# A change to a kernel

A Trainium2 kernel in Tile. Each change is traced through the code before it is run; then its result is given, and at the end why.

## The inputs

From the reference program:

~~~python
D_MODEL = 1024
BATCH = 1
SEQ = 512
DEPTH = 1
GRID_W = 64
CTX_LEN = 256
D_MIX = D_MODEL
RMS_EPS = 1e-6
A_WIDTH = D_MIX // 4
A_HEADS = 4
A_HD = A_WIDTH // A_HEADS
A_CONV = 4
LRU_C = 8.0
A_COLS = 2 * A_WIDTH
B_WIDTH = D_MIX // 4
B_HD = 64
B_HEADS = B_WIDTH // B_HD
DECAY_RANK = 64
ICLR_RANK = 64
GATE_RANK = 64
GN_EPS = 64e-5
B_COLS = 3 * B_WIDTH + DECAY_RANK + ICLR_RANK + GATE_RANK
B_SPLITS = (B_WIDTH, 2 * B_WIDTH, 3 * B_WIDTH, 3 * B_WIDTH + DECAY_RANK,
            3 * B_WIDTH + DECAY_RANK + ICLR_RANK)
C_WIDTH = D_MIX // 2
C_HD = 64
C_HEADS = C_WIDTH // C_HD
WIN_H = 8
WIN_W = 16
C_COLS = 3 * C_WIDTH
IN_COLS = A_COLS + B_COLS + C_COLS
N_EXPERTS = 32
TOP_K = 4
D_FF = D_MODEL
SWIGLU_ALPHA = 1.702
SWIGLU_LIMIT = 7.0
MOE_BLOCK = 128
kernel_name = 'hybrid_lru_rwkv7_natten_moe_dit'
~~~

The reference program's inputs, by name, type and shape:

~~~text
x: float32 [1, 512, 1024]
c: float32 [1, 1024]
ctx: float32 [1, 256, 1024]
c_ctx: float32 [1024]
ada_w: float32 [1, 1024, 6144]
ada_b: float32 [1, 6144]
norm_mix_g: float32 [1, 1024]
norm_ffn_g: float32 [1, 1024]
w_in: float32 [1, 1024, 3008]
w_out: float32 [1, 1024, 1024]
lru_conv_w: float32 [1, 2, 4, 256]
lru_conv_b: float32 [1, 2, 256]
lru_wr: float32 [1, 2, 4, 64, 64]
lru_br: float32 [1, 2, 256]
lru_wi: float32 [1, 2, 4, 64, 64]
lru_bi: float32 [1, 2, 256]
lru_lambda: float32 [1, 2, 256]
rwkv_mu: float32 [1, 2, 960]
rwkv_w0: float32 [1, 2, 256]
rwkv_w2: float32 [1, 2, 64, 256]
rwkv_a0: float32 [1, 2, 256]
rwkv_a2: float32 [1, 2, 64, 256]
rwkv_g2: float32 [1, 64, 256]
rwkv_kk: float32 [1, 256]
rwkv_ka: float32 [1, 256]
rwkv_rk: float32 [1, 4, 64]
rwkv_lnx_g: float32 [1, 256]
rwkv_lnx_b: float32 [1, 256]
na_rpb: float32 [1, 8, 15, 31]
router_w: float32 [1, 1024, 32]
router_b: float32 [1, 32]
moe_w_gu: float32 [1, 32, 1024, 2048]
moe_b_gu: float32 [1, 32, 2048]
moe_w_dn: float32 [1, 32, 1024, 1024]
moe_b_dn: float32 [1, 32, 1024]
final_g: float32 [1024]
~~~

## The kernel

This version passes the check below. Parts that the changes do not touch are left out, as marked.

~~~python
import contextlib
from contextlib import ExitStack
import numpy as np
import concourse.bass as bass
import concourse.tile as tile
from concourse import mybir
from concourse._compat import with_exitstack
from concourse.masks import make_identity
F32 = mybir.dt.float32
F32R = mybir.dt.float32r
BF16 = mybir.dt.bfloat16
I32 = mybir.dt.int32
# ... lines 13 to 16 left out
PSUM = bass.MemoryType.PSUM
DRAM = bass.MemoryType.DRAM
IOA = bass.IndirectOffsetOnAxis
D = 1024
N_TOK = 512
NCX = 256
NL = 512
T = NCX + NL
SEG = ((0, NCX), (NCX, T))
A0, B0, C0 = 0, 512, 1472
CEXP = float(np.exp(-0.5))
PRA = [('c', 8), ('cctx', 8), ('gmix', 8), ('ab', 16)]
PRB = [('convw', 16), ('convb', 4), ('br', 4), ('bi', 4), ('lam', 4), ('mu', 16),
       ('w0', 4), ('a0', 4), ('kk', 2), ('ka', 2), ('rk', 2), ('lnxg', 2), ('lnxb', 2)]
PO = {}
for _l in (PRA, PRB):
    _o = 0
    for _n, _c in _l:
        PO[_n] = _o
        _o += _c
    assert _o <= 128
def drive(gens):
    live = [[g, n, 0.0] for g, n in gens]
    while live:
        for item in list(live):
            item[2] += item[1]
            while item[2] >= 1:
                item[2] -= 1
                try:
                    next(item[0])
                except StopIteration:
                    live.remove(item)
                    break
def chain(a, b, n):
    yield from a
    for _ in range(n):
        next(b, None)
        yield
def idle(n):
# ... lines 56 to 62 stand in the diff
    def pool(self, c, **k):
        return c.enter_context(self.tc.tile_pool(**k))
    def loads(self, ctx, right):
        nc, I, ident = self.nc, self.I, self.ident
        V, S_, P_, G_ = nc.vector, nc.scalar, nc.tensor, nc.gpsimd
        self.mp = mp = self.pool(right, name="mp", bufs=1, side="right")
        self.p0 = p0 = ctx.enter_context(ExitStack())
        self.ps0 = ps0 = self.pool(p0, name="ps0", bufs=2, space=PSUM)
        xs = self.pool(p0, name="xs", bufs=1)
        row = lambda ap: ap.rearrange("(k p) -> k p", p=128)
        flat = lambda ap: ap.rearrange("d (t p) -> (d t) p", p=128)
        pra = xs.tile([128, 128], F32, name="pra")
        prb = xs.tile([128, 128], F32, name="prb")
        V.memset(pra, 0.0)
        V.memset(prb, 0.0)
        def prow(q, t, name, src):
            o = PO[name]
            q.dma_start(t[o:o + src.shape[0], :src.shape[1]], src)
        prow(nc.sync, pra, 'c', row(I['c'][0]))
        prow(nc.sync, pra, 'cctx', row(I['c_ctx']))
        prow(S_, pra, 'gmix', row(I['norm_mix_g'][0]))
        prow(S_, pra, 'ab', row(I['ada_b'][0][0:2048]))
        self.epsc = epsc = mp.tile([128, 2], F32, name="epsc")
        V.memset(epsc[:, 0:1], 1e-6)
        V.memset(epsc[:, 1:2], 64e-5)
        self.x_sb = x_sb = xs.tile([128, 6, D], F32, name="x_sb")
        for i, src in ((0, I['ctx'][0]), (2, I['x'][0][0:256]), (4, I['x'][0][256:512])):
            nc.sync.dma_start(x_sb[:, i:i + 2, :], src.rearrange("(i p) d -> p i d", p=128))
        self.xT = xs.tile([128, 8, T], F32, name="xT")
        self.ht = self.pool(p0, name="ht", bufs=2)
        self.ph = ctx.enter_context(ExitStack())
        self.hp = self.pool(self.ph, name="hp", bufs=1, side="right")
        self.wr = self.pool(self.ph, name="wr", bufs=2, side="right")
        self.psI = self.pool(self.ph, name="psI", bufs=4, space=PSUM, side="right")
# ... lines 97 to 109 left out
        self.dp = self.pool(ctx, name="mdram", bufs=1, space=DRAM)
    def late_loads(self):
        nc, I, prb = self.nc, self.I, self.prb
        G_ = nc.gpsimd
# ... lines 114 to 128 left out
        self.w2a2 = w2a2 = self.mq.tile([128, 2, 256], F32, name="w2a2")
# ... lines 130 to 132 left out
        self.g2 = self.mq.tile([64, 256], F32, name="g2")
        G_.dma_start(self.g2, I['rwkv_g2'][0])
    def constants(self):
        nc, ident, mp, xs = self.nc, self.ident, self.mp, self.xs
        V, G_ = nc.vector, nc.gpsimd
        onesf = xs.tile([128, 128], F32, name="onesf")
        V.memset(onesf, 1.0)
        self.hsel = hsel = self.mq.tile([128, 2], F32, name="hsel")
# ... lines 141 to 143 left out
        self.i2 = i2 = self.mq.tile([128, 64], F32, name="i2")
        V.tensor_copy(i2[0:64, :], ident[0:64, 0:64])
        V.tensor_copy(i2[64:128, :], ident[64:128, 64:128])
        self.onesbd = onesbd = self.mq.tile([128, 128], F32, name="onesbd")
# ... lines 148 to 165 left out
        def own(src, name):
            t = self.mq.tile([128, 64], F32, name=name)
# ... lines 168 to 173 left out
        self.m3 = m3 = self.mq.tile([128, 3, 64], F32, name="m3")
# ... lines 175 to 179 left out
        self.smask = smask = self.mq.tile([128, 256], F32, name="smask")
        G_.memset(smask, 1.0)
        G_.memset(smask.rearrange("p (c t) -> p c t", t=64)[:, :, 0:1], 0.0)
    def first_norm(self, ctx):
        nc, ident, mp, p0, x_sb, epsc = self.nc, self.ident, self.mp, self.p0, self.x_sb, self.epsc
        V, S_, P_, G_ = nc.vector, nc.scalar, nc.tensor, nc.gpsimd
        mm = P_.matmul
        bank = lambda nm: self.ps0.tile([128, 512], F32, tag="b", name=nm)
        pa = mp.tile([128, 40], F32, name="pa")
# ... lines 189 to 191 left out
        V.tensor_copy(pa, b[:, :40])
# ... lines 193 to 195 left out
        S_.activation(sg, pa[:, 0:16], AF.Sigmoid)
        V.tensor_tensor(cond[:, :, 0:2], pa[:, 0:16].rearrange("p (v k) -> p k v", v=2), sg.rearrange("p (v k) -> p k v", v=2), op=ALU.mult)
# ... lines 198 to 206 left out
        parts = ((0, NCX, (0, 1), 1), (NCX, T, (2, 3, 4, 5), 0))
# ... lines 208 to 217 left out
        self.hh = hh = self.hp.tile([128, 8, T], F32R, name="hh")
        self.hl = hl = self.hp.tile([128, 8, T], F32R, name="hl")
        self.ws0 = []
        for hf in range(2):
# ... lines 222 to 232 left out
            V.tensor_tensor(mc.rearrange("p (c h s) v -> p c h s v", c=2, h=2)[:, :, hf], b[:, :256].rearrange("p (s c v) -> p c s v", s=4, c=2)[:, :, :, 0:2],
                            pa[:, 24:40].rearrange("p (c h s) -> p c h s", c=2, h=2)[:, :, hf].unsqueeze(3).to_broadcast([128, 2, 4, 2]), op=ALU.add)
            sl = slice(8 + hf * 4, 12 + hf * 4)
            V.scalar_tensor_tensor(mc[:, sl, :], mc[:, sl, :], 1.0, pa[:, 16 + hf * 4:20 + hf * 4].unsqueeze(2).to_broadcast([128, 4, 2]), op0=ALU.add, op1=ALU.mult)
            for k in range(hf * 4, hf * 4 + 4):
                for a, e, tiles, v in parts:
                    S_.activation(hh[:, k, a:e], xT[:, k, a:e], AF.Identity, scale=mc[:, 8 + k, v:v + 1], bias=mc[:, k, v:v + 1])
                    V.tensor_scalar(xT[:, k, a:e], xT[:, k, a:e], mc[:, 8 + k, v:v + 1], mc[:, k, v:v + 1], op0=ALU.mult, op1=ALU.add)
                V.tensor_tensor(hl[:, k, :], xT[:, k, :], hh[:, k, :], op=ALU.subtract)
                if k < 2:
                    self.ws0.append(self.w_split(self.w_first, k))
        b = bank("b")
        P_.transpose(b[:, :128], self.prb, ident)
        V.tensor_copy(pb, b[:, :128])
        self.hb = hb = mp.tile([128, 16], F32, name="hb")
        self.hbo = {}
        for i, n_ in enumerate(('br', 'bi', 'w0', 'a0')):
            self.hbo[n_] = i * 4
            V.tensor_scalar(hb[:, i * 4:i * 4 + 4], pb[:, PO[n_]:PO[n_] + 4], 0.5, None, op0=ALU.mult)
        self.bias_table(self.xs)
        p0.close()
    def col(self, name, j=0):
        return self.pb[:, PO[name] + j:PO[name] + j + 1]
    def hcol(self, name, j):
        return self.hb[:, self.hbo[name] + j:self.hbo[name] + j + 1]
    def open_projection(self):
        self.sg = self.pool(self.ph, name="sg", bufs=2, side="right")
    def w_load(self, cols):
        nc = self.nc
        w_in = self.I['w_in'][0]
# ... lines 263 to 269 stand in the diff
        nc, wr = self.nc, self.wr
        h = wr.tile([128, 8, 128], F32R, tag="whi", name="whi")
        l = wr.tile([128, 8, 128], F32R, tag="wlo", name="wlo")
        sl = slice(q * 128, (q + 1) * 128)
        if scale is None:
            nc.scalar.copy(h, t[:, :, sl])
            nc.vector.tensor_tensor(l, t[:, :, sl], h, op=ALU.subtract)
        else:
            nc.scalar.activation(h, t[:, :, sl], AF.Copy, scale=scale)
            nc.vector.scalar_tensor_tensor(l, t[:, :, sl], scale, h, op0=ALU.mult, op1=ALU.subtract)
        return h, l
    def banks(self, ctxt):
        bl = self.psI.tile([128, 512], F32, tag="b", name="pl")
        return self.psI.tile([128, 512], F32, tag="b", name="pc") if ctxt else None, bl
    def project(self, w, banks, ks=range(8)):
        mm = self.nc.tensor.matmul
        h, l = w
        bc, bl = banks
        for k in ks:
            for wi, (wt, xs_) in enumerate(((h, (self.hh, self.hl)), (l, (self.hh,)))):
                for xi, xx in enumerate(xs_):
                    first = (k == 0 and wi == 0 and xi == 0)
                    last = (k == 7 and wi == 1)
                    mm(bl, wt[:, k, :], xx[:, k, NCX:T], start=first, stop=last)
                    if bc is not None:
                        mm(bc[:, :NCX], wt[:, k, :], xx[:, k, 0:NCX], start=first, stop=last)
    def projections(self, tasks):
        flat = []
# ... lines 298 to 323 left out
    def lru(self, pL, psL, xa, ga, yA):
        nc, mp = self.nc, self.mp
        V, S_, P_, G_ = nc.vector, nc.scalar, nc.tensor, nc.gpsimd
# ... lines 327 to 331 left out
        S_.activation(e_, e_, AF.Exp, scale=-1.0)
# ... lines 333 to 346 left out
        for ct in range(2):
            qs = pL.tile([128, 2, T], F32, tag="qs", name="qs")
            aa, hx = [], []
            for d in range(2):
                dc = d * 2 + ct
                xc = pL.tile([128, T], F32, tag="xc", name="xc")
# ... lines 353 to 362 left out
                for g_, pn in ((0, 'br'), (1, 'bi')):
                    t = pL.tile([128, T], F32, tag=f"g{g_}{d if g_ == 0 else ''}", name="gt")
# ... lines 365 to 369 left out
                th = pL.tile([128, T], F32, tag="th", name="th")
# ... lines 371 to 373 left out
                sq = pL.tile([128, T], F32, tag="sq", name="sq")
                S_.activation(sq, gt[0], AF.Square)
                V.scalar_tensor_tensor(qs[:, d, :], sq, 1.0, th, op0=ALU.add, op1=ALU.mult)
                h = pL.tile([128, T], F32, tag=f"hx{d}", name="hx")
# ... lines 378 to 383 left out
            for d in range(2):
# ... lines 385 to 389 left out
                else:
                    V.tensor_tensor_scan(out=hsc[:, 0:NCX][:, ::-1], data0=y[:, 0:NCX][:, ::-1], data1=u[:, 0:NCX][:, ::-1], initial=0.0, op0=ALU.mult, op1=ALU.add)
                    V.tensor_tensor_scan(out=hsc[:, NCX:T][:, ::-1], data0=y[:, NCX:T][:, ::-1], data1=u[:, NCX:T][:, ::-1], initial=hsc[:, 0:1], op0=ALU.mult, op1=ALU.add)
# ... lines 393 to 395 left out
            z = pL.tile([128, T], F32, tag="xc", name="z")[:, :NL]
# ... lines 397 to 401 left out
            V.tensor_tensor(hs[0][:, NCX:T], hs[0][:, NCX:T], hs[1][:, NCX:T], op=ALU.add)
            V.scalar_tensor_tensor(yA[:, ct, :], z, 0.5, hs[0][:, NCX:T], op0=ALU.mult, op1=ALU.mult)
            yield
    def keys(self, tp, psE):
        nc, mp = self.nc, self.mp
        V, S_, P_, G_ = nc.vector, nc.scalar, nc.tensor, nc.gpsimd
# ... lines 408 to 410 left out
        for ct in range(2):
            kk = self.kn[:, ct, :]
            V.tensor_scalar(kk, self.kx[:, ct, :], self.col('kk', ct), None, op0=ALU.mult)
            sq = tp.tile([128, T], F32, tag="st", name="sq")
            S_.activation(sq, kk, AF.Square)
            b = psE.tile([128, 512], F32, tag="b", name="n2")
            for i in range(6):
                mm(b[:, i * 2:i * 2 + 2], sq[:, i * 128:(i + 1) * 128], self.hsel, start=True, stop=True)
# ... lines 419 to 422 left out
            nb = tp.tile([128, T], F32, tag="st", name="nb")
# ... lines 424 to 436 left out
    def early(self, g, ep, psE, res):
        nc = self.nc
        V, S_, P_, G_ = nc.vector, nc.scalar, nc.tensor, nc.gpsimd
# ... lines 440 to 445 left out
        def one(d):
            XA = ep.tile([128, 2, 2, 128], F32, tag="XA", name="XA", bufs=4)
            BK = ep.tile([128, 2, 3, 128], F32, tag="BK", name="BK", bufs=4)
            PC = ep.tile([128, 2, 2], F32, tag="PC", name="PC", bufs=4)
            ba = ep.tile([128, 4, 64], F32, tag="ba", name="ba", bufs=4)
            if not lat:
                lo, hi = (g * 128, g * 128 + 128) if d == 0 else (NCX - g * 128 - 128, NCX - g * 128)
            else:
                q = (g - 2) * 128
                lo, hi = (NCX + q, NCX + q + 128) if d == 0 else (T - q - 128, T - q)
# ... lines 456 to 463 left out
            for b, dst, pn in zip(bs, (sgm, ag), ('w0', 'a0')):
                for ct in range(2):
                    bv = b[:, ct * 128:(ct + 1) * 128]
                    bv = bv[:, ::-1] if d else bv
                    S_.activation(dst[:, ct, :], bv, AF.Tanh, scale=0.5, bias=self.hcol(pn, d * 2 + ct))
            yield
            V.tensor_scalar(sgm, sgm, 1.0, None, op0=ALU.add)
            Sc = ep.tile([128, 2, 128], F32, tag="Sc", name="Sc")
            V.tensor_tensor_scan(out=Sc.rearrange("p e t -> p (e t)"), data0=self.smask, data1=sgm.rearrange("p e t -> p (e t)"), initial=0.0, op0=ALU.mult, op1=ALU.add)
            Pt = ep.tile([128, 2, 2, 65], F32, tag="Pt", name="Pt", bufs=2)
            G_.memset(Pt[:, :, :, 0:1], 1.0)
            S_.activation(Pt[:, :, :, 1:65], c64(Sc), AF.Exp, scale=-0.5 * CEXP)
            iP = ep.tile([128, 2, 128], F32, tag="iP", name="iP", bufs=2)
            S_.activation(iP, Sc, AF.Exp, scale=0.5 * CEXP)
            yield
            G_.tensor_copy(PC, Pt[:, :, :, 64])
            V.tensor_tensor(c64(XA[:, :, 0, :]), c64(tv(self.kn)), Pt[:, :, :, 0:64], op=ALU.mult)
            V.scalar_tensor_tensor(sgm, ag, 1.0, tv(self.kn), op0=ALU.add, op1=ALU.mult)
            V.scalar_tensor_tensor(BK[:, :, 0, :], sgm, -0.5, iP, op0=ALU.mult, op1=ALU.mult)
            yield
            bs = [psE.tile([128, 512], F32, tag="b", name="ba") for _ in range(2)]
            for ct in range(2):
                for c in range(2):
                    cs = slice(c * 64, (c + 1) * 64)
                    for h, b in enumerate(bs):
                        r = slice(h * 64, (h + 1) * 64)
                        mm(b[cs, ct * 64:(ct + 1) * 64], BK[r, ct, 0, cs], XA[r, ct, 0, cs], start=True, stop=True)
            for h, b in enumerate(bs):
# ... lines 492 to 498 stand in the diff
                V.tensor_scalar(ag[:, ct, :], ag[:, ct, :], self.kah[:, ct:ct + 1], self.ka1[:, ct:ct + 1], op0=ALU.mult, op1=ALU.add)
            V.tensor_tensor(ag, ag, tv(self.kx), op=ALU.mult)
            V.tensor_tensor(BK[:, :, 1, :], ag, iP, op=ALU.mult)
            if lat:
                kv = rev(self.KS[:, :, lo - NCX:hi - NCX])
                if g < 4:
                    S_.copy(kv, ag)
                else:
                    V.tensor_tensor(kv, kv, ag, op=ALU.add)
                V.tensor_tensor(c64(XA[:, :, 1, :]), c64(tv(self.rx, NCX)), Pt[:, :, :, 1:65], op=ALU.mult)
            res[(g, d)] = dict(XA=XA, BK=BK, PC=PC, ba=ba)
            yield
        a, b_ = one(0), one(1)
        next(a)
        yield
        for _ in range(3):
            next(a)
            next(b_)
            yield
        next(b_)
        nc.sync.dma_start(P, bass.AP(tensor=bad.tensor, offset=bad.offset, ap=[[16 * 65, 64], [64, 16], [1, 16]]))
        next(a)
        yield
        next(b_)
        yield
        for _ in range(WAITP):
            yield
# ... lines 526 to 538 left out
        for d in range(2):
            nc.sync.dma_start(md[d].rearrange("w b f -> b w f"), M[d * 32:(d + 1) * 32].rearrange("b w t j -> b w (t j)"))
            CX = ep.tile([128, 2, 4, 16], F32, tag="CX", name="CX", bufs=4)
            src = bass.AP(tensor=md.tensor, offset=md[d].offset, ap=[[16, 128], [2048, 8], [1, 16]])
# ... lines 543 to 545 left out
    def late(self, g, d, lp, psR, u, st):
        nc, ident = self.nc, self.ident
        V, S_, P_, G_ = nc.vector, nc.scalar, nc.tensor, nc.gpsimd
        mm = P_.matmul
        lat = g >= 2
        XA, BK, PC, ba, CX = u['XA'], u['BK'], u['PC'], u['ba'], u['CX']
# ... lines 552 to 561 left out
        def mask(j, msk):
            G_.tensor_tensor(AM[:, j], ba, msk.unsqueeze(1).to_broadcast([128, 4, 64]), op=ALU.mult)
        def blocks(w, dst):
            G_.tensor_tensor(dst.rearrange("p u (q t) -> p u q t", t=16), CX[:, w].unsqueeze(2).to_broadcast([128, 4, 4, 16]),
# ... lines 566 to 572 left out
        for ct in range(2):
# ... lines 574 to 585 left out
        for ct in range(2):
# ... lines 587 to 624 left out
        for hu, ct, h in units:
# ... lines 626 to 635 left out
        for ct in range(2):
# ... lines 637 to 683 left out
    def finish(self, fp, psR, yB):
        nc, ident = self.nc, self.ident
        V, S_, P_, G_ = nc.vector, nc.scalar, nc.tensor, nc.gpsimd
# ... lines 687 to 693 left out
        for ct in range(2):
# ... lines 695 to 709 left out
        S_.activation(var, var, AF.Sqrt, scale=1.0 / 64, bias=self.epsc[:, 1:2])
# ... lines 711 to 713 left out
        for ct in range(2):
# ... lines 715 to 719 left out
            V.tensor_tensor(q, b, self.vx[:, ct, NCX:T], op=ALU.mult)
# ... lines 721 to 740 left out
        nc.gpsimd.dma_start(rq, self.I['na_rpb'][0].rearrange("h a b -> h (a b)"))
        nc.gpsimd.tensor_copy(rr, rq[:, ::-1])
        nc.gpsimd.dma_start(rpd[16:16 + 3720].rearrange("(h a) -> h a", h=8), rr)
    def masks(self, p):
        nc = self.nc
        V, G_ = nc.vector, nc.gpsimd
        cl = p.tile([128, 1], F32, name="cl")
        cli = p.tile([128, 1], I32, name="cli")
        G_.iota(cl, [[0, 1]], base=0, channel_multiplier=1, allow_small_or_imprecise_dtypes=True)
        V.tensor_copy(cli, cl)
        V.tensor_scalar(cli, cli, 15, None, op0=ALU.bitwise_and)
        V.tensor_copy(cl, cli)
        kc = p.tile([128, 32], F32, name="kc")
        G_.iota(kc, [[1, 32]], base=0, channel_multiplier=0, allow_small_or_imprecise_dtypes=True)
        st = p.tile([128, 1], F32, name="wst")
        dd = p.tile([128, 32], F32, name="wdd")
        self.MK = MK = p.tile([128, 3, 32], F32, name="MK")
        for kind in range(3):
            if kind == 0:
                V.tensor_scalar(st, cl, -8.0, 0.0, op0=ALU.add, op1=ALU.max)
            elif kind == 1:
                V.tensor_copy(st, cl)
            else:
                V.tensor_scalar(st, cl, 8.0, 16.0, op0=ALU.add, op1=ALU.min)
            ge = MK[:, kind, :]
            V.tensor_scalar(dd, kc, st[:, 0:1], None, op0=ALU.subtract)
            V.tensor_scalar(ge, dd, 0.0, None, op0=ALU.is_ge)
# ... lines 768 to 774 stand in the diff
        rpd = self.rpd
# ... lines 776 to 793 stand in the diff
            BM = W['BM', h] = p.tile([128, 3, 256], F32, tag="BM", name="BM")
            for kd_, rel in enumerate((0, -8, -16)):
                o = 264 - (rel + 16)
                sv = bass.AP(tensor=RB.tensor, offset=RB[:, h % 2, o:o + 1].offset, ap=[RB.ap[0], [-8, 4], [-31, 8], [-1, 8]])
                G_.tensor_tensor(BM[:, kd_, :].rearrange("p (a r c) -> p a r c", a=4, r=8), sv,
                                 self.MK[:, kd_, :].rearrange("p (a c) -> p a c", a=4).unsqueeze(2).to_broadcast([128, 4, 8, 8]), op=ALU.add)
        def scores(i):
            h, j = i // 4, i % 4
            hr = slice((h % 2) * 64, (h % 2) * 64 + 64)
            b = psA.tile([128, 512], F32, tag="s", name="s")
            qv = QT[:, h % 2, j * 128:(j + 1) * 128]
            for o, a in ((0, NCX + koff[j]), (256, 0)):
                mm(b[:, o:o + 256], qv, KT[:, h % 2, a:a + 256], start=True, stop=False)
                mm(b[:, o:o + 256], qv[hr], KT[hr, 2, a:a + 256], start=False, stop=True)
            mx = p.tile([128, 8], F32, tag="mx", name="mx")
            pe = p.tile([128, 512], F32, tag="pe", name="pe")
            sw = pe[:, 0:256]
            V.tensor_tensor(sw, b[:, 0:256], W['BM', h][:, kind[j], :], op=ALU.add)
            V.tensor_reduce(mx[:, 0:1], sw, axis=AX.X, op=ALU.max)
            V.tensor_reduce(mx[:, 1:2], b[:, 256:512], axis=AX.X, op=ALU.max)
            V.tensor_scalar(mx[:, 2:3], mx[:, 0:1], mx[:, 1:2], -1.0, op0=ALU.max, op1=ALU.mult)
            S_.activation(sw, sw, AF.Exp, bias=mx[:, 2:3], accum_out=mx[:, 3:4])
            S_.activation(pe[:, 256:512], b[:, 256:512], AF.Exp, bias=mx[:, 2:3], accum_out=mx[:, 4:5])
            W[('pe', i)] = pe, mx
        def norm(i):
            pe, mx = W[('pe', i)]
            V.tensor_tensor(mx[:, 5:6], mx[:, 3:4], mx[:, 4:5], op=ALU.add)
            V.reciprocal(mx[:, 5:6], mx[:, 5:6])
            V.tensor_scalar(pe, pe, mx[:, 5:6], None, op0=ALU.mult)
        def turn(i):
            pe, mx = W.pop(('pe', i))
            b = psA.tile([128, 512], F32, tag="t", name="t")
            for t in range(4):
                P_.transpose(b[:, t * 128:(t + 1) * 128], pe[:, t * 128:(t + 1) * 128], ident)
            pT = p.tile([128, 512], F32, tag="pT", name="pT")
            S_.copy(pT, b)
            W[('pT', i)] = pT
        def values(i):
            h, j = i // 4, i % 4
            ct = h // 2
            pT = W.pop(('pT', i))
            if h % 2 == 0 and j == 0:
                W['o'] = psA.tile([128, 512], F32, tag="o", name="o")
            hs = slice((h % 2) * 64, (h % 2) * 64 + 64)
            vt = vtiles[j] + (0, 1)
            for t in range(4):
                mm(W['o'][hs, j * 128:(j + 1) * 128], VT[:, h % 2, vt[t]], pT[:, t * 128:(t + 1) * 128], start=(t == 0), stop=(t == 3))
            if h % 2 == 1 and j == 3:
                S_.copy(yC[:, ct, :].rearrange("p (r g c) -> p g r c", g=4, c=16), W['o'].rearrange("p (g r c) -> p g r c", g=4, c=16))
        with self.tc.high_priority(offset=300):
            load(0)
            table(0)
        yield
        load_v(0)
        yield
        load(1)
        load_v(1)
        yield
# ... lines 852 to 866 stand in the diff
            if i < 32:
                norm(i)
            if i <= 32:
                yield
    def heads(self, ctx, right, yA, yB, yC, ex):
# ... lines 872 to 877 stand in the diff
        sA = ctx.enter_context(ExitStack())
        q1 = self.pool(sA, name="q1", bufs=1)
        self.wa = q1.tile([128, T], F32, name="wa")
        self.gl = q1.tile([64, NL], F32, name="glo")
        self.kx, self.vx, self.kn = (q1.tile([128, 2, T], F32, name=n) for n in ("kx", "vx", "kn"))
        self.rx, self.KS = (q1.tile([128, 2, NL], F32, name=n) for n in ("rx", "KS"))
        sg = self.sg
        sE = ctx.enter_context(ExitStack())
        sL = ctx.enter_context(ExitStack())
        pL = self.pool(sL, name="pL", bufs=1)
        psL = self.pool(sL, name="psL", bufs=2, space=PSUM)
        I = self.I
        self.bd = bd = pL.tile([128, 2, 2, 2, 128], F32, name="bd")
        G_.memset(bd, 0.0)
        for g_, nm in enumerate(('lru_wr', 'lru_wi')):
            for d in range(2):
                for h in range(2):
                    G_.dma_start(bd[h * 64:(h + 1) * 64, d, g_, :, h * 64:(h + 1) * 64],
                                 I[nm][0][d].rearrange("(t h) i j -> h i t j", h=2)[h])
        xa = [pL.tile([128, T], F32, name=f"xa{q}") for q in range(2)]
        ga = [pL.tile([128, NL], F32, name=f"ga{q}") for q in range(2)]
        def use_xa(q):
            def f(bc, bl):
                S_.copy(xa[q][:, 0:NCX], bc[:, :NCX])
                S_.copy(xa[q][:, NCX:T], bl)
            return True, f
        def use_ga(q):
            return False, lambda bc, bl: S_.copy(ga[q], bl)
        mu = self.pb[:, PO['mu']:PO['mu'] + 16]
        c0t = self.mp.tile([128, 8], F32, name="c0t")
        V.tensor_tensor(c0t, mu[:, 0:8], mu[:, 8:16], op=ALU.add)
        V.tensor_scalar(c0t, c0t, -1.0, 1.0, op0=ALU.mult, op1=ALU.add)
        def shift(out, bnk, j, a, n, P=128):
            S_.activation(out[:P, a:a + n], bnk[:P, :n], AF.Copy, scale=c0t[:P, j:j + 1])
            V.scalar_tensor_tensor(out[:P, a + 1:a + n], bnk[:P, 0:n - 1], mu[:P, j:j + 1], out[:P, a + 1:a + n], op0=ALU.mult, op1=ALU.add)
            V.scalar_tensor_tensor(out[:P, a:a + n - 1], bnk[:P, 1:n], mu[:P, 8 + j:9 + j], out[:P, a:a + n - 1], op0=ALU.mult, op1=ALU.add)
        def use_b(j, t, ctxt=True, P=128):
            def f(bc, bl):
                if ctxt:
                    shift(t, bc, j, 0, NCX, P)
                    shift(t, bl, j, NCX, NL, P)
                else:
                    shift(t, bl, j, 0, NL, P)
# ... lines 921 to 929 stand in the diff
                q, blk = self.qd[ct], 64 * 512
                for w, o_, st_ in ((0, 0, 3), (1, 1, 1)):
                    nc.sync.dma_start(bass.AP(tensor=q.tensor, offset=q.offset + o_ * blk, ap=[[st_ * blk, 2], [512, 64], [1, 512]]), t[:, w, 0:NL].bitcast(F32))
            return False, f, 0.125
        def kv(bc, bl):
            t = sg.tile([128, T], F32, tag="st", name="st")
            S_.copy(t[:, 0:NCX], bc[:, :NCX])
            o, i = grid(t[:, NCX:T], bl, 8)
            S_.copy(o, i)
# ... lines 939 to 945 stand in the diff
                V.tensor_tensor(t[:, 1, 0:NCX], bc[:, :NCX], t[:, 0, 0:NCX], op=ALU.subtract)
                V.tensor_tensor(lo, i, o, op=ALU.subtract)
                nc.sync.dma_start(self.kd[ct].rearrange("w p t -> p w t"), t.bitcast(F32))
            return True, f
        def turn_v(ct, t):
            vt = sg.tile([128, 2, 9, 64], F32, tag="vt", name="vt", bufs=1)
            at = [0, 128] + [NCX + 128 * e for e in range(4)] + [NCX + 64 + 128 * e for e in range(3)]
            for i0, n in ((0, 4), (4, 4), (8, 1)):
                b = self.psI.tile([128, 512], F32, tag="b", name="vT")
                for i in range(n):
                    P_.transpose(b[:, i * 128:(i + 1) * 128], t[:, at[i0 + i]:at[i0 + i] + 128], self.ident)
                V.tensor_copy(vt[:, :, i0:i0 + n, :], b[:, :n * 128].rearrange("p (i h c) -> p h i c", i=n, h=2))
            for h in range(2):
                nc.sync.dma_start(self.vd[ct * 2 + h].rearrange("p (a c) -> p a c", a=9), vt[:, h])
        def use_v(ct):
            def f(bc, bl):
                t = kv(bc, bl)
                self.rest.append(lambda: turn_v(ct, t))
            return True, f
        tasks = [([(A0, 256)], [use_xa(0), use_xa(1)]),
                 ([(A0 + 256, 256)], [use_ga(0), use_ga(1)]),
                 ([(B0 + 256, 256)], [use_b(2, self.kx[:, 0]), use_b(3, self.kx[:, 1])]),
                 ([(B0 + 768, 192), (C0, 64)], [use_b(6, self.wa), use_b(7, self.gl, False, 64)]),
                 ([(B0 + 512, 256)], [use_b(4, self.vx[:, 0]), use_b(5, self.vx[:, 1])]),
                 ([(B0, 256)], [use_b(0, self.rx[:, 0], False), use_b(1, self.rx[:, 1], False)])]
        for p_ in range(2):
            tasks.append(([(C0 + 1024 + p_ * 256, 256)], [use_v(p_ * 2), use_v(p_ * 2 + 1)]))
# ... lines 973 to 983 left out
            for _ in range(3):
                if next(lru, 'end') == 'end':
                    done = True
                    break
            if not done:
                next(proj)
                np_ += 1
        self.np_ = np_
        sL.close()
        psE = psR = self.pool(sA, name="psE", bufs=4, space=PSUM)
        while np_ < 10:
            next(proj)
            np_ += 1
        ep = self.pool(sE, name="ep", bufs=1)
        self.sq = self.pool(self.ph, name="sq", bufs=1, side="right")
        res = {}
        def begin():
            yield from self.keys(sg, psE)
            yield from self.early(0, ep, psE, res)
        beg, ear = begin(), self.early(1, ep, psE, res)
        drive([(proj, 1), (chain(beg, ear, 4), 2)])
        self.ph.close()
        l1 = self.pool(sE, name="l1", bufs=1)
        self.YD = yB
        sts = []
        for d in range(2):
            st = dict(n=0, S=[l1.tile([128, 2, 64], F32, name=f"S{d}{i}") for i in range(2)], G=[l1.tile([128, 2, 64], F32, name=f"G{d}{i}") for i in range(2)])
# ... lines 1011 to 1026 stand in the diff
                live = [self.late(g, d, lp, psR, res.pop((g, d)), sts[d]) for d in range(2)] + [nxt]
                while live:
                    for x in list(live):
                        if next(x, 'end') == 'end':
                            live.remove(x)
                        else:
                            yield
        mod = self.modulations(aw2, psM, ex)
# ... lines 1035 to 1048 stand in the diff
        wo = {}
        def load(p, c_, hf):
            wo[c_, hf] = p.tile([128, 4, 512], F32, name=f"wo{c_}{hf}")
            nc.sync.dma_start(wo[c_, hf], wv[c_, hf])
        load(self.pool(right, name="wa", bufs=1, side="right"), 1, 0)
        psO = self.pool(right, name="psO", bufs=4, space=PSUM, side="right")
        sP.close()
        wb = self.pool(right, name="wb", bufs=1, side="right")
        load(wb, 0, 0)
        self.out = ych, wo, psO, [psO.tile([128, 512], F32, tag="o", name="o") for _ in range(4)]
        banks = self.out[3]
        def ahead():
            for k in (4, 5, 6, 7, 0, 1):
                for i in range(4):
                    P_.matmul(banks[i], ych[k][:, i * 128:(i + 1) * 128], wo[k // 4, 0][:, k % 4], start=(k == 4), stop=False)
                    yield
        drive([(self.finish(self.pool(sP, name="fp", bufs=1), psR, yB), 1), (ahead(), 4)])
        for c_ in range(2):
            load(wb, c_, 1)
        sP.close()
        sE.close()
        sA.close()
    def modulations(self, p, ps, ex):
        nc, I = self.nc, self.I
        V, G_ = nc.vector, nc.gpsimd
        mr = self.mr
        G_.memset(mr, 0.0)
        nc.gpsimd.dma_start(mr[0:128:32, 0:2, :], I['ada_b'][0][2048:6144].rearrange("(r j f) -> j r f", r=2, j=4))
# ... lines 1077 to 1093 left out
        yield from ex.biases(lambda: p.tile([128, 1024], F32, tag="aw", name="aw"))
    def output(self, right, yA, yB, yC, ex, ep):
        nc, I, ident = self.nc, self.I, self.ident
        V, S_, P_, G_ = nc.vector, nc.scalar, nc.tensor, nc.gpsimd
        mm = P_.matmul
        ych, wo, psO, banks = self.out
        op_ = self.pool(right, name="op", bufs=1, side="right")
        ps = self.pool(right, name="psT", bufs=2, space=PSUM, side="right")
        mods = [op_.tile([128, D], F32, name=f"mod{m}") for m in (2, 3, 4)] + [ex.mod5b]
# ... lines 1103 to 1105 left out
        ex.open_router(right, ep)
# ... lines 1107 to 1109 left out
        self.wl = {s: ex.load_w(s - NR) for s in SEQ_POS[:NS]}
# ... lines 1111 to 1170 left out
                ex.logits(xT, lgs[i - 1], range(4, 8))
                choose(i - 1)
                finish(i - 1)
            turn(xms[i], 0)
            lgs.append(bank())
            product(b, i, 1, range(5, 7), 0)
            ex.logits(xT, lgs[i], range(4))
            product(b, i, 1, range(7, 8), -1)
            residual(b, i, 1)
            scaled(i, 1)
            if i == 3:
                turn(xms[3], 1)
                ex.logits(xT, lgs[3], range(4, 8))
            nc.scalar.dma_start(ex.acc[i * 128:(i + 1) * 128], x[i])
            square(i, 1)
            scale(i)
        choose(3)
        finish(3)
        scr = x[0]
        ex.route(ep, lambda nm: psO.tile([128, 512], F32, tag="o", name=nm), lambda nm: ps.tile([128, 512], F32, tag="t", name=nm),
                 scr[:, :256].bitcast(BF16).rearrange("p (a b) -> p a b", a=4), scr[:, 512:].rearrange("p (a b c) -> p a b c", a=4, b=4), x[1])
NE = 32
FF = 1024
NS = 1
NR = NE - NS
NI = 64
CAPS = [192, 192, 160] + [128] * 4 + [96] * 9 + [64] * 13 + [32] * 2 + [128] * NS
# ... lines 1198 to 1204 stand in the diff
    r = PARTS.get(CAPS[s], (CAPS[s],))
    return [(n, sum(r[:i])) for i, n in enumerate(r)]
def tiles(n):
    return 1 if n > 64 else 128 // n
COLS = {}
for _T in (1, 2, 4):
    for _s in range(NE):
        for _x, (_n, _b) in enumerate(parts_of(_s)):
            if tiles(_n) == _T:
                COLS[_s, _x] = len(COLS)
NCOL = len(COLS)
OVER = 128 * NCOL
def span(T_):
    c = [COLS[s, x] for s in range(NE) for x, (n, b) in enumerate(parts_of(s)) if tiles(n) == T_]
    return min(c), max(c) + 1
class Experts:
    def __init__(self, tc, I, ident):
        self.tc, self.I, self.ident, self.nc = tc, I, ident, tc.nc
        self.w_gu, self.b_gu, self.w_dn, self.b_dn = (I[n][0] for n in ('moe_w_gu', 'moe_b_gu', 'moe_w_dn', 'moe_b_dn'))
    def constants(self, cp, zp, dp):
        nc = self.nc
        V, G_ = nc.vector, nc.gpsimd
        self.iota = cp.tile([128, NE], F32, name="iota")
        G_.iota(self.iota, [[1, NE]], base=0, channel_multiplier=0, allow_small_or_imprecise_dtypes=True)
        pf = cp.tile([128, 1], F32, name="pf")
        G_.iota(pf, [[0, 1]], base=0, channel_multiplier=1, allow_small_or_imprecise_dtypes=True)
        self.tok = cp.tile([128, 4], F32, name="tokid")
        G_.iota(self.tok, [[128, 4]], base=0, channel_multiplier=1, allow_small_or_imprecise_dtypes=True)
        self.pe = cp.tile([128, 1], F32, name="pe")
        iota1 = zp.tile([128, 128], F32, name="iota1")
        G_.iota(iota1, [[1, 128]], base=1, channel_multiplier=0, allow_small_or_imprecise_dtypes=True)
        self.pat = cp.tile([128, 128], BF16, name="iota128")
        V.tensor_copy(self.pat, iota1)
        self.second = n = CAPS[SEQ_POS[1]]
# ... lines 1239 to 1249 left out
        G_.affine_select(self.ub, self.onesb, pattern=[[1, 128]], compare_op=ALU.is_gt, fill=0.0, base=0, channel_multiplier=-1)
# ... lines 1251 to 1294 left out
    def open_ring(self, c):
        self.pools, self.turn = [(c.enter_context(self.tc.tile_pool(name="m_w", bufs=WA)), WA)], 0
        self.gp = c.enter_context(self.tc.tile_pool(name="m_g", bufs=1))
    def widen_ring(self, c):
        self.pools.append((c.enter_context(self.tc.tile_pool(name="m_w2", bufs=WB - WA)), WB - WA))
# ... lines 1300 to 1302 left out
    def load_w(self, e, after=None, last=False):
        nc = self.nc
        fixed = isinstance(e, int)
        wg = self.w_gu[e] if fixed else self.w_gu[bass.ds(e, 1)].rearrange("o d f -> (o d) f")
        wd = self.w_dn[e] if fixed else self.w_dn[bass.ds(e, 1)].rearrange("o d f -> (o d) f")
# ... lines 1308 to 1329 left out
        S_, G_ = nc.scalar, nc.gpsimd
# ... lines 1331 to 1353 left out
    def open_router(self, c, ep):
        nc = self.nc
        G_ = nc.gpsimd
# ... lines 1357 to 1364 left out
        tp = self.tp = c.enter_context(self.tc.tile_pool(name="m_r", bufs=1, side="right"))
# ... lines 1366 to 1392 left out
    def route(self, ep, bank, bank2, scr, od, more):
        nc, tc, tp = self.nc, self.tc, self.tp
        V, S_, P_, G_ = nc.vector, nc.scalar, nc.tensor, nc.gpsimd
# ... lines 1396 to 1414 left out
        V.scalar_tensor_tensor(key, cnt, float(NE), self.desc, op0=ALU.mult, op1=ALU.add)
# ... lines 1416 to 1443 left out
        V.tensor_scalar(one, iota[:, :NE], self.order[:, SEQ_POS[1]:SEQ_POS[1] + 1], None, op0=ALU.is_equal)
# ... lines 1445 to 1525 left out
        G_ = nc.gpsimd
# ... lines 1527 to 1563 left out
    def open_groups(self, c):
        pool = lambda **k: c.enter_context(self.tc.tile_pool(**k))
        self.sl = pool(name="m_l", bufs=1)
        self.sp = pool(name="m_s", bufs=1)
        self.pa = pool(name="m_pa", bufs=6, space=PSUM)
# ... lines 1569 to 1638 left out
    def group(self, subs, wts, pick, X):
        nc, sp, pt, ident, mod5b, b3 = self.nc, self.sp, self.pt, self.ident, self.mod5b, self.b3
        V, mm = nc.vector, nc.tensor.matmul
        bank = lambda nm: self.pa.tile([128, 512], F32, tag="b", name=nm)
# ... lines 1643 to 1762 left out
    def run(self, wl, ep):
        nc, tc = self.nc, self.tc
        s0 = SEQ_POS[0]
        X = self.turned([(128, None, None, None)], [self.rows])
        banks = lambda i, second: sum((2 if n > 64 else 1) if second else 4 // tiles(n) for n, b in parts_of(SEQ_POS[i]))
        e = None
        subs2, R = self.groups_of(SEQ_POS[1]), [self.rows2]
        ordered = ExitStack()
        ordered.enter_context(tc.manual_schedule(engines={mybir.EngineType.PE}))
# ... lines 1772 to 1775 left out
        for i, s in enumerate(SEQ_POS):
            more = i + 1 < NE
            if more:
                s2 = SEQ_POS[i + 1]
# ... lines 1780 to 1784 left out
            if more:
                X = self.turned(subs, R)
                if i + 2 < NE:
                    subs2 = self.groups_of(SEQ_POS[i + 2])
# ... lines 1789 to 1804 left out
        ordered.close()
# ... lines 1806 to 1808 left out
        with tc.If(n_over > 0), tc.tile_pool(name="m_x", bufs=1) as xp:
# ... lines 1810 to 1827 left out
            with tc.For_i(0, n_over, 1) as i:
                e = nc.sync.value_load(iti[0:1, bass.ds(i, 1)], min_val=0, max_val=NE - 1)
                wts = self.load_w(e)
                ec = xp.tile([128, 2], F32, name="xec")
                nc.sync.dma_start(ec[:, 0:1], self.xe[bass.ds(i, 1)].to_broadcast([128, 1]))
                V.tensor_tensor(ec[:, 1:2], ec[:, 0:1], self.pe, op=ALU.is_equal)
                tb = xp.tile([128, 2], F32, name="xtb")
                for h in range(2):
                    nc.sync.dma_start(tb[h * 64:(h + 1) * 64], self.tab[OVER:].rearrange("(b p) v -> b p v", p=64)[bass.ds(i, 1)].rearrange("o p v -> (o p) v"))
# ... lines 1837 to 1841 left out
_INS = ['x', 'c', 'ctx', 'c_ctx', 'ada_w', 'ada_b', 'norm_mix_g', 'norm_ffn_g', 'w_in', 'w_out',
# ... lines 1843 to 1848 left out
def tile_block(ctx: ExitStack, tc: tile.TileContext, I, out: bass.AP):
    nc = tc.nc
    V, S_, G_ = nc.vector, nc.scalar, nc.gpsimd
    pool = lambda c, **k: c.enter_context(tc.tile_pool(**k))
    cp = pool(ctx, name="cp", bufs=1)
    dp = pool(ctx, name="dp", bufs=1, space=DRAM)
# ... lines 1855 to 1858 left out
    right = ctx.enter_context(ExitStack())
    yp = pool(right, name="yp", bufs=1, side="right")
    yA = yp.tile([128, 2, NL], F32, name="yA")
    yB = yp.tile([128, 2, NL], F32, name="yB")
    yC = yp.tile([128, 4, NL], F32, name="yC")
    left = ctx.enter_context(ExitStack())
    m.mq = pool(left, name="mq", bufs=1)
    with tc.tile_pool(name="zp", bufs=1) as zp:
        m.loads(ctx, right)
# ... lines 1868 to 1870 left out
        m.first_norm(ctx)
    with ExitStack() as mx:
        m.heads(mx, right, yA, yB, yC, ex)
    left.close()
    ep = pool(ctx, name="m_one", bufs=1)
    ex.mod5b = ep.tile([128, D], F32, name="mod5b")
    with ExitStack() as mo:
        ex.open_ring(mo)
        m.output(right, yA, yB, yC, ex, ep)
        right.close()
        ex.open_groups(mo)
        ex.widen_ring(mo)
        ex.run(m.wl, ep)
    fp = pool(ctx, name="fin", bufs=1)
# ... lines 1885 to 1894 left out
        S_.activation(o, t, AF.Square, accum_out=st[:, a:a + 1])
# ... lines 1896 to 1899 left out
def kernel(**inputs):
# ... lines 1901 to 1903 left out
    from concourse import mybir as _mybir
    from concourse.bass_utils import run_bass_kernel_spmd as _run
# ... lines 1906 to 1916 left out
~~~

## The check

Each version is built for the chip and then run in the instruction-level simulator with its race detector on. The run must end, and the outputs must be finite and agree with the reference within bounds. A version can fail by a data race, a semaphore race, a deadlock, NaN or inf, wrong values, a read of memory that it has not written, or a refusal by the build. The simulator fills memory that was never written with NaN and refuses most reads of bytes that still belong to an earlier tile. Tile gives a tile its slot at its first write; tiles of one tag take their slots in the order in which the code first writes them, while other ready work may be reordered; a deadlock over slots is found when the kernel is built.

## Change 1, to the kernel above

~~~diff
--- before.py
+++ after.py
@@ -56,7 +56,7 @@
     for _ in range(n):
         yield
 WAITP = 2
-ATT0 = 8
+ATT0 = 4
 class Mixer:
     def __init__(self, tc, I, ident):
         self.tc, self.I, self.ident, self.nc = tc, I, ident, tc.nc
@@ -263,7 +263,7 @@
         t = self.wr.tile([128, 8, 256], F32, tag="wraw", name="wraw")
         o = 0
         for c0, w in cols:
-            nc.scalar.dma_start(t[:, :, o:o + w], w_in[:, c0:c0 + w].rearrange("(k p) c -> p k c", p=128))
+            nc.sync.dma_start(t[:, :, o:o + w], w_in[:, c0:c0 + w].rearrange("(k p) c -> p k c", p=128))
             o += w
         return t
     def w_split(self, t, q, scale=None):
@@ -492,7 +492,7 @@
                 S_.copy(ba.rearrange("p (e h) t -> p e h t", h=2)[:, :, h], b[:, :128].rearrange("p (e t) -> p e t", e=2))
             for c in range(2):
                 dst = bass.AP(tensor=bad.tensor, offset=bad[d * 8 + c].offset, ap=[[64, 64], [2 * 64 * 65, 4], [1, 64]])
-                S_.dma_start(dst, ba[c * 64:(c + 1) * 64])
+                nc.sync.dma_start(dst, ba[c * 64:(c + 1) * 64])
             yield
             S_.copy(BK[:, :, 2, :], tv(self.vx))
             for ct in range(2):
@@ -768,7 +768,7 @@
             V.tensor_scalar(dd, dd, 15.0, None, op0=ALU.is_le)
             V.tensor_tensor(ge, ge, dd, op=ALU.mult)
             V.tensor_scalar(ge, ge, 1e30, -1e30, op0=ALU.mult, op1=ALU.add)
-    def attention(self, p, psA, yC):
+    def attention(self, p, pq, psA, yC):
         nc, ident = self.nc, self.ident
         V, S_, P_, G_ = nc.vector, nc.scalar, nc.tensor, nc.gpsimd
         mm = P_.matmul
@@ -776,18 +776,18 @@
         kind = (0, 1, 1, 2)
         koff = (0, 64, 192, 256)
         vtiles = ((2, 3), (6, 7), (7, 8), (4, 5))
-        QT = p.tile([128, 2, 512], F32R, name="QT", bufs=1)
-        KT = p.tile([128, 3, T], F32R, name="KT", bufs=1)
-        VT = p.tile([128, 2, 9, 64], F32, name="VT", bufs=1)
-        RB = p.tile([128, 2, 266], F32, name="RB", bufs=1)
+        QT = pq.tile([128, 2, 512], F32R, name="QT", bufs=1)
+        KT = pq.tile([128, 3, T], F32R, name="KT", bufs=1)
+        VT = pq.tile([128, 2, 9, 64], F32, name="VT", bufs=1)
+        RB = pq.tile([128, 2, 266], F32, name="RB", bufs=1)
         W = {}
         def load(h):
             ct, o = h // 2, h % 2
             kd = self.kd[ct]
             nc.sync.dma_start(RB[:, o, 0:265], bass.AP(tensor=rpd.tensor, offset=rpd.offset + 16 + 201 - 7 * 31 + h * 465, ap=[[31, 8], [1, 16], [1, 265]]))
-            G_.dma_start(QT[:, o], self.qd[ct, o])
-            G_.dma_start(KT[:, o], bass.AP(tensor=kd.tensor, offset=kd.offset + o * 64 * T, ap=[[0, 2], [T, 64], [1, T]]))
-            G_.dma_start(KT[o * 64:(o + 1) * 64, 2], kd[1, o * 64:(o + 1) * 64])
+            nc.sync.dma_start(QT[:, o], self.qd[ct, o])
+            nc.sync.dma_start(KT[:, o], bass.AP(tensor=kd.tensor, offset=kd.offset + o * 64 * T, ap=[[0, 2], [T, 64], [1, T]]))
+            nc.sync.dma_start(KT[o * 64:(o + 1) * 64, 2], kd[1, o * 64:(o + 1) * 64])
         def load_v(h):
             nc.sync.dma_start(VT[:, h % 2], self.vd[h].rearrange("p (a c) -> p a c", a=9))
         def table(h):
@@ -852,15 +852,15 @@
         for i in range(34):
             if i >= 2:
                 values(i - 2)
-                if i % 4 == 1 and i < 28:
+                if i % 4 == 2 and 4 < i < 28:
                     load_v(i // 4 + 1)
                 yield
             if i < 32:
                 scores(i)
                 if i % 4 == 1 and i < 28:
                     table(i // 4 + 1)
-                if i % 4 == 3 and i < 24:
-                    load(i // 4 + 2)
+                if i % 4 == 0 and 0 < i < 28:
+                    load(i // 4 + 1)
                 yield
             if 1 <= i <= 32:
                 turn(i - 1)
@@ -872,6 +872,7 @@
         nc, tc = self.nc, self.tc
         V, S_, P_, G_ = nc.vector, nc.scalar, nc.tensor, nc.gpsimd
         self.open_projection()
+        self.masks(self.mq)
         self.qd = self.dp.tile([4, 2, 128, 512], F32, name="qd")
         self.kd = self.dp.tile([4, 2, 128, T], F32, name="kd")
         self.vd = self.dp.tile([8, 128, 9 * 64], F32, name="vd")
@@ -921,9 +922,13 @@
             return ctxt, f
         def grid(out, bl, c):
             return out.rearrange("p (g r c) -> p r g c", g=64 // c, c=c), bl.rearrange("p (r g c) -> p r g c", g=64 // c, c=c)
+        def qk_home(ct):
+            if ct % 2:
+                return yC.rearrange("p a b -> p (a b)")[:, :2 * T].rearrange("p (w t) -> p w t", w=2).bitcast(F32R)
+            return self.sq.tile([128, 2, T], F32R, tag="qk", name="qk")
         def use_q(ct):
             def f(bc, bl):
-                t = self.sq.tile([128, 2, T], F32R, tag="qk", name="qk")
+                t = qk_home(ct)
                 o, i = grid(t[:, 0, 0:NL], bl, 16)
                 S_.copy(o, i)
                 V.tensor_tensor(grid(t[:, 1, 0:NL], bl, 16)[0], i, o, op=ALU.subtract)
@@ -939,7 +944,7 @@
             return t
         def use_k(ct):
             def f(bc, bl):
-                t = self.sq.tile([128, 2, T], F32R, tag="qk", name="qk")
+                t = qk_home(ct)
                 (o, i), lo = grid(t[:, 0, NCX:T], bl, 8), grid(t[:, 1, NCX:T], bl, 8)[0]
                 S_.copy(t[:, 0, 0:NCX], bc[:, :NCX])
                 S_.copy(o, i)
@@ -1011,16 +1016,16 @@
             G_.memset(st['S'][0], 0.0)
             sts.append(st)
         pa = self.pool(sE, name="pa", bufs=2)
-        pa1 = self.pool(sE, name="pa1", bufs=1)
+        sQ = ctx.enter_context(ExitStack())
         sW = ctx.enter_context(ExitStack())
+        pq = self.pool(sQ, name="pq", bufs=1, side="right")
         aw2 = self.pool(sW, name="aw2", bufs=2, side="right")
         sX = ctx.enter_context(ExitStack())
         psM = self.pool(sX, name="psM", bufs=1, space=PSUM, side="right")
         psA = self.pool(sX, name="psA", bufs=1, space=PSUM, side="right")
-        self.masks(pa1)
         sP = ctx.enter_context(ExitStack())
         lp = self.pool(sP, name="lp", bufs=2)
-        att = self.attention(pa, psA, yC)
+        att = self.attention(pa, pq, psA, yC)
         def rule():
             for g in range(6):
                 nxt = iter(()) if g == 5 else self.early(g + 1, ep, psE, res) if g else ear
@@ -1035,14 +1040,15 @@
         run = rule()
         next(att)
         def attend():
-            yield from idle(2)
+            yield from idle(1)
             yield from chain(idle(0), att, 1)
-            yield from idle(2)
+            yield from idle(1)
             yield from chain(idle(0), att, 1)
             yield from idle(ATT0)
             yield from att
-        drive([(run, 2), (attend(), 1), (chain(idle(2), mod, 1000), 0.25)])
+        drive([(run, 2), (attend(), 1), (chain(idle(1), mod, 1000), 0.25)])
         sW.close()
+        sQ.close()
         sX.close()
         ych = [yA[:, 0], yA[:, 1], yB[:, 0], yB[:, 1]] + [yC[:, c_] for c_ in range(4)]
         wv = I['w_out'][0].rearrange("(c k p) (h f) -> c h p k f", k=4, p=128, h=2)
@@ -1198,7 +1204,7 @@
 PARTS = {192: (128, 64), 160: (128, 32), 96: (64, 32)}
 SIG7 = float(1.0 / (1.0 + np.exp(-1.702 * 7.0)))
 assert len(CAPS) == NE
-SEQ_POS = list(range(NR, NE)) + [29, 28, 20, 8, 27, 3, 23, 7, 15, 21, 2, 26, 25, 0, 22, 5, 19, 11, 18, 4, 12, 24, 16, 1, 9, 10, 14, 17, 13, 6, 30]
+SEQ_POS = list(range(NR, NE)) + [29, 11, 12, 3, 24, 4, 13, 17, 10, 27, 23, 0, 16, 6, 25, 7, 5, 9, 30, 28, 1, 20, 15, 14, 21, 8, 19, 2, 18, 26, 22]
 assert sorted(SEQ_POS) == list(range(NE))
 WB, WA = 8, 6
 def parts_of(s):
~~~

### Trace

1. The diff in order.
- `ATT0 = 8` becomes 4: the number of yields that `attend()` idles before it runs `att` freely.
- `w_load`: the `wraw` load moves from the ACT queue to SP. F32 weights into an F32 tile.
- `early`: the store of `ba` into `bad` moves from ACT to SP.
- `attention` takes a second pool `pq`, and QT, KT (both F32R), VT and RB (both F32) come from it.
- `load(h)`: three loads, into QT, KT and KT's third plane, move from `G_` to `nc.sync`.
- `load_v` now fires at `i % 4 == 2 and 4 < i < 28`, and `load` at `i % 4 == 0 and 0 < i < 28` with head `i // 4 + 1`.
- `heads`: `self.masks(self.mq)` runs early, and `pa1` is gone.
- `qk_home(ct)`: odd `ct` stages in a view of yC, even `ct` in the `qk` tag of `self.sq`.
- `pq` is opened on the right in `sQ`, below `aw2`. The idles shrink, and `sQ.close()` follows `sW.close()`.
- SEQ_POS gets another order.

2. `w_load` on SP. Does anything forbid it? `t` is `[128, 8, 256]` F32. The first task loads 256 columns from `w_in` in one DMA, and the fourth task loads 192 and then 64. Neither side changes dtype, and none of the loads transposes. The slot is still the `wraw` tag, first written by this DMA. Tile puts the semaphore on the DMA whichever queue issues it. Nothing fails here.

3. `ba` to `bad`. `ba = ep.tile([128, 4, 64], F32, ...)` is filled by `S_.copy` for both h before `nc.sync.dma_start(dst, ba[c * 64:(c + 1) * 64])`. The producer used to sit on the issuing engine and is now on another one, so a semaphore is needed, and Tile generates it from the tracked write of `ba`. The later read of `bad` into `P` was on `nc.sync` already. One queue does not order this store before the later read, but that edge is a tracked DRAM access as before. `bad`'s creation is left out. Its dtype is not seen, but a plain DMA issued from ACT is HWDGE just like one from SP, so the dtype rule is unchanged by this move.

4. Loads by head, run by hand. Up front come `load(0)`, `table(0)`, `load_v(0)`, `load(1)` and `load_v(1)`. At i=1, `table(1)` reads RB[:,1], loaded up front. At i=4, after `scores(4)`, `load(2)` overwrites parity 0, whose last reader in program order was `scores(3)`. At i=5, `table(2)` reads RB[:,0]. At i=8, `scores(8)` is head 2, already loaded; then `load(3)` fills parity 1 after `scores(7)`. The last trip is i=24, `load(7)`, with `table(7)` at i=25 and `scores(28)` after it. Every head from 2 to 7 is loaded once and before use.

5. `load_v`: at i=6, `load_v(2)` takes VT[:,0] after `values(4)`, and head 0 ended with `values(3)` at i=5. Head 2 starts at `values(8)`, i=10. The last is i=26, `load_v(7)` into slot 1; head 5 ended with `values(23)` at i=25, and head 7 begins at `values(28)`, i=30. The indices hold.

6. Are the three moved loads legal on SP? Dtypes first.
- `QT = pq.tile([128, 2, 512], F32R, ...)` and `KT = pq.tile([128, 3, T], F32R, ...)`.
- `self.qd = self.dp.tile([4, 2, 128, 512], F32, name="qd")` and `self.kd = ... F32`.
- `nc.sync.dma_start(QT[:, o], self.qd[ct, o])` reads float32 and writes float32r.
- `nc.sync.dma_start(KT[:, o], bass.AP(tensor=kd.tensor, ...))` does the same, as does `nc.sync.dma_start(KT[o * 64:(o + 1) * 64, 2], kd[1, ...])`.

The Trainium skill's DMA page ("DMA: Bandwidth & Descriptors") says that a cast in a DMA works only from GpSimd, that a float32r destination always counts as a cast because even a float32r source is read as float32, and that these feature limits are enforced at build time. No bitcast on either side of these three lines removes the difference. By contrast the staging stores write `t[:, w, 0:NL].bitcast(F32)` and `t.bitcast(F32)` from `nc.sync`, so they move float32 to float32. The old lines used `G_`, the one issuer allowed to cast. The first call that meets the rule is `load(0)`, traced when `next(att)` runs its first section; its RB load is F32, and the QT line directly after it is refused.

7. `qk_home` in yC. yC is `[128, 4, 512]` F32, 2048 columns. The view takes 2*768 = 1536 as `[128, 2, 768]`, bitcast to F32R, in bounds. `use_q` writes planes 0 and 1 in 0:NL, and its DMA reads only those; `use_k` writes both planes over 0:NCX and NCX:T. All bytes that leave have been written. The next odd `ct` rewrites the same bytes, a tracked WAR against the DMA. Attention's first write of `yC[:, ct, :]` follows the same way. Nothing unwritten is read.

8. `masks(self.mq)`. Does MK outlive its uses? `left.close()` comes after `heads`, and MK is read in `table` inside `heads`. The names are cl, cli, kc, wst, wdd and MK; the printed `mq` names do not include them, and the lines that make other `mq` tiles are left out. Growth is 4+4+128+4+128+384 = 652 bytes per partition before padding. Too small to pursue, and the total cannot be formed.

9. Pool order. On the right, `pq` opens before `aw2`; `sW.close()` frees `aw2`, then `sQ.close()` frees `pq`. The stack order is right. QT, KT, VT and RB, 4096+9216+4608+2128 = 20048 bytes, only move from `pa` to the other side.

10. Pacing and SEQ_POS. ATT0 and the idles change only trace order. `next(att)` runs before `drive`, after `self.ph.close()`, when all projections have been traced, so qd, kd and vd have writers. SEQ_POS after 31 holds each of 0 to 30 once; its second entry stays 29, so `self.second` is unchanged at 32. The lines that use later entries are partly left out; what is printed indexes by the list.

11. Weighing. The new reuse of yC, the load indices and the pools all close. The moved F32-to-F32R loads do not: they ask a hardware descriptor queue for a cast, on every schedule and before anything runs. The forecast is that the build refuses the kernel at the QT load in `load(0)`.

Verdict before the run: the build refuses it (chance of passing: 5 in 100).

### Result

The version was refused by the build.

~~~text
ValueError: only gpsimd can initiate dmas that cast (dtypes that differ, or float32r to float32r), but attempted to cast in_=AP(tensor=Tile(name='qd_599', shape=VecI64([4, 2, 128, 512]), dtype=dt.float32, base_partition=0, manual_sbuf_range=None, manual_base_name=None, donated_from=None), offset=0, ap=[[512, 128], [1, 512]], const_val=None, runtime_checks=(), dep_tracking_offset=None) to out=AP(tensor=Tile(name='QT_2389', shape=VecI64([128, 2, 512]), dtype=dt.float32r, base_partition=0, manual_sbuf_range=None, manual_base_name=None, donated_from=None), offset=0, ap=[[1024, 128], [1, 512]], const_val=None, runtime_checks=(), dep_tracking_offset=None)
  line 1879, in tile_block: m.heads(mx, right, yA, yB, yC, ex)
  line 1041, in heads: next(att)
  line 844, in attention: load(0)
  line 788, in load: nc.sync.dma_start(QT[:, o], self.qd[ct, o])
~~~

## Trying a fix

Step 6 found this fault: the message names qd_599 as float32 and QT_2389 as float32r, refused at line 788 in load(0). A repair needs GpSimd to issue that load and the two KT loads below it, since float32r matmuls consume them.

~~~diff
--- before.py
+++ after.py
@@ -786,7 +786,7 @@
             kd = self.kd[ct]
             nc.sync.dma_start(RB[:, o, 0:265], bass.AP(tensor=rpd.tensor, offset=rpd.offset + 16 + 201 - 7 * 31 + h * 465, ap=[[31, 8], [1, 16], [1, 265]]))
-            nc.sync.dma_start(QT[:, o], self.qd[ct, o])
-            nc.sync.dma_start(KT[:, o], bass.AP(tensor=kd.tensor, offset=kd.offset + o * 64 * T, ap=[[0, 2], [T, 64], [1, T]]))
-            nc.sync.dma_start(KT[o * 64:(o + 1) * 64, 2], kd[1, o * 64:(o + 1) * 64])
+            G_.dma_start(QT[:, o], self.qd[ct, o])
+            G_.dma_start(KT[:, o], bass.AP(tensor=kd.tensor, offset=kd.offset + o * 64 * T, ap=[[0, 2], [T, 64], [1, T]]))
+            G_.dma_start(KT[o * 64:(o + 1) * 64, 2], kd[1, o * 64:(o + 1) * 64])
         def load_v(h):
             nc.sync.dma_start(VT[:, h % 2], self.vd[h].rearrange("p (a c) -> p a c", a=9))
~~~

GpSimd may cast, so all three refusals go; RB, VT, `wraw` and `ba` move float32 to float32 and stay on SP. The new load positions still follow the last reader of each half and precede `table` and `scores`. What the refusal may have hidden is the 652 bytes in `mq`, the staging view of yC, and the new SEQ_POS in partly unprinted expert code. These are moderate risks, so a pass is likely. Chance of passing: 80 in 100.

The patched version passed the check.

The pass confirms that the three loads are accepted once GpSimd issues them; the patched version was not run on a chip. The patch cures the fault for the check and gives up the move of these loads to SP. The first try says that a repair "needs GpSimd"; it does not have to: `.bitcast(F32)` on the three destinations, as in the `use_q` and `use_k` stores, would make both sides float32. The try's statement that RB and `ba` move float32 to float32 rests on left-out lines, the dtypes of `rpd` and `bad`; the build accepted these DMAs on SP.

## Why change 1 failed

The rule comes from the build and from the DMA page of the Trainium skill: a DMA with a float32r destination counts as a cast, and a cast belongs to GpSimd alone. Before the change the same F32 to F32R copies stood on `G_`, the one issuer allowed to cast. The staging stores on `nc.sync` ask for no cast: with `.bitcast(F32)` on the source, both of their sides are float32.

On a chip. The build refuses this version, so no program exists and nothing reaches a chip.

The trace in hindsight. The forecast was right, and by the true cause. Step 6 decided it, and it holds. Recounted and found to hold: 652 bytes in step 8, 20048 in step 9, and 0 to 30 once each in step 10.

Step 3 gives a wrong reason for the semaphore on `ba`: one was needed before the move too, because issuing a DMA from ACT does not wait for ACT's earlier copies to complete. Its conclusion, that Tile orders the two, is unaffected.

Step 3 rested on a left-out line, the dtype of `bad`; step 8 left the `mq` total unformed, and step 10 the later uses of SEQ_POS. The patched version keeps all of these, as well as the yC staging, the load indices and the pool order, so the check raised no objection to them together. No run tested one of them alone. No second fault showed.

To carry over. When a DMA moves from `nc.gpsimd` to `nc.sync` or `nc.scalar`, compare the dtypes of both sides: dtypes that differ count as a cast, and so does any float32r destination, and a cast is refused there. Leave such a load on `nc.gpsimd`, or, for a float32r destination loaded from a DRAM tile whose values were staged as float32r, as `qd` and `kd` were here, look whether a `.bitcast(F32)` view against that float32 source makes it a plain copy.
